# A change to a kernel

A Trainium2 kernel in Tile. Each change is traced through the code before it is run; then its result is given, and at the end why.

## The inputs

From the reference program:

~~~python
D_MODEL = 1024
BATCH = 1
SEQ = 1024
DEPTH = 1
MLSTM_HEADS = 4
MLSTM_HEAD_DIM = 256
MLSTM_WIDTH = MLSTM_HEADS * MLSTM_HEAD_DIM
CONV_WIDTH = 4
CHUNK = 64
POOL_WINDOWS = (2, 4, 8, 16)
POOL_GROUPS = len(POOL_WINDOWS)
POOL_GROUP_DIM = 128
POOL_WIDTH = POOL_GROUPS * POOL_GROUP_DIM
N_BRANCHES = 2
D_FF = int(math.ceil((8 * D_MODEL / 3) / 256) * 256)
EPS = 1e-6
SPLIT_SIZES = (2 * MLSTM_WIDTH, MLSTM_WIDTH, MLSTM_WIDTH, MLSTM_HEADS, MLSTM_HEADS, POOL_WIDTH, N_BRANCHES * D_MODEL)
N_IN = sum(SPLIT_SIZES)
kernel_name = "hybrid_mlstm_pool_gated_block"
_drawn_inputs = setup_inputs
def setup_inputs(seed: int = 0) -> dict:
    key = jax.random.key(seed)
    ks = jax.random.split(key, 20)
    nrm = lambda k, shape, scale: jax.random.normal(k, shape, jnp.float32) * scale
    return {
        "x": nrm(ks[0], (BATCH, SEQ, D_MODEL), 1.0),
        "norm1_g": 1.0 + nrm(ks[1], (DEPTH, D_MODEL), 0.02),
        "w_in": nrm(ks[2], (DEPTH, D_MODEL, N_IN), D_MODEL ** -0.5),
        "conv_qk": nrm(ks[3], (DEPTH, CONV_WIDTH, 2 * MLSTM_WIDTH), CONV_WIDTH ** -0.5),
        "b_igate": nrm(ks[4], (DEPTH, MLSTM_HEADS), 0.1),
        "b_fgate": jnp.tile(jnp.linspace(3.0, 6.0, MLSTM_HEADS, dtype=jnp.float32)[None], (DEPTH, 1))
                   + nrm(ks[5], (DEPTH, MLSTM_HEADS), 0.1),
        "mh_norm_g": 1.0 + nrm(ks[6], (DEPTH, MLSTM_WIDTH), 0.02),
        "w_pool": nrm(ks[7], (DEPTH, POOL_GROUPS, POOL_GROUP_DIM, POOL_GROUP_DIM), POOL_GROUP_DIM ** -0.5),
        "pool_scale": 1.0 + nrm(ks[8], (DEPTH, POOL_WIDTH), 0.1),
        "w_branch_a": nrm(ks[9], (DEPTH, MLSTM_WIDTH, D_MODEL), MLSTM_WIDTH ** -0.5),
        "w_branch_b": nrm(ks[10], (DEPTH, POOL_WIDTH, D_MODEL), POOL_WIDTH ** -0.5),
        "b_gate": nrm(ks[11], (DEPTH, N_BRANCHES * D_MODEL), 0.01),
        "w_out": nrm(ks[12], (DEPTH, D_MODEL, D_MODEL), D_MODEL ** -0.5),
        "norm2_g": 1.0 + nrm(ks[13], (DEPTH, D_MODEL), 0.02),
        "w_ffn_gate": nrm(ks[14], (DEPTH, D_MODEL, D_FF), D_MODEL ** -0.5),
        "w_ffn_up": nrm(ks[15], (DEPTH, D_MODEL, D_FF), D_MODEL ** -0.5),
        "w_ffn_down": nrm(ks[16], (DEPTH, D_FF, D_MODEL), D_FF ** -0.5),
        "final_norm_g": 1.0 + nrm(ks[17], (D_MODEL,), 0.02),
    }
def setup_inputs(seed=0):
    import zlib
    import numpy as np
    out = dict(_drawn_inputs(seed))
    spreads = {}
    factors = {'norm1_g': 3.864,
     'b_igate': 64.0,
     'mh_norm_g': 8.0,
     'b_gate': 21.437,
     'norm2_g': 4.108,
     'final_norm_g': 8.251}
    for name, (base, spread) in spreads.items():
        noise = np.random.default_rng([zlib.crc32(name.encode()), seed]).standard_normal(out[name].shape)
        drawn = base * np.exp(spread * noise) if base else spread * noise
        out[name] = __import__('jax').numpy.asarray(drawn.astype(out[name].dtype))
    for name, factor in factors.items():
        out[name] = (out[name] * factor).astype(out[name].dtype)
    return out
~~~

## The kernel

This version passes the check below. Parts that the changes do not touch are left out, as marked.

~~~python
from contextlib import ExitStack
import concourse.bass as bass
import concourse.tile as tile
from concourse import mybir
from concourse._compat import with_exitstack
F32 = mybir.dt.float32
F32R = mybir.dt.float32r
AF = mybir.ActivationFunctionType
ALU = mybir.AluOpType
P = 128
S = 1024
D = 1024
KT = D // P
KH = KT // 2
NT = S // P
H = 4
DH = 256
CW = 4
WINDOWS = (2, 4, 8, 16)
PADW = 16
# ... lines 21 to 26 stand in the diff
C_ID, C_TRI, C_ONE, C_BIG, C_INV = 0, 128, 256, 384, 512
C_END = C_INV + 16
A_N1, A_CONV, A_MH, A_PS, A_BG, A_N2, A_NF, A_IF, A_BIF = 0, 8, 72, 80, 84, 100, 108, 116, 180
A_END = 188
# ... lines 31 to 43 stand in the diff
    nc.sync.dma_start(out=par, in_=params)
    nc.sync.dma_start(out=cst, in_=consts)
    ident = cst[:, C_ID:C_ID + P]
    tri = cst[:, C_TRI:C_TRI + P]
    ones = cst[:, C_ONE:C_ONE + P]
    bigm = cst[:, C_BIG:C_BIG + P]
    nhalf = const.tile([P, NT], F32, name="nhalf")
    nc.gpsimd.memset(nhalf, -0.5)
    rsb = const.tile([P, S], F32, name="rsb")
    rs1 = const.tile([P, NT], F32, name="rs1")
    enm = const.tile([P, NT, H], F32, name="enm")
    cd = const.tile([P, NT, NT, H], F32, name="cd")
    z_d = dram.tile([Z_END, P, S], F32, name="z_d")
    x2_d = dram.tile([KT, P, S], F32, name="x2_d")
    g_d = dram.tile([NFF, P, S], F32, name="g_d")
    r_d = dram.tile([H, S], F32, name="r_d")
    def col(base, j):
# ... lines 61 to 68 stand in the diff
        return raw[:, :n]
    def split(hi, lo, src):
        nc.scalar.copy(out=hi, in_=src)
        nc.vector.tensor_sub(out=lo, in0=src, in1=hi.bitcast(F32))
    def parts(pl, tag, src, name):
        hi = pl.tile([P, S], F32R, tag=tag, name=name + "h")
        lo = pl.tile([P, S], F32R, tag=tag, name=name + "l")
        n = src.shape[-1]
        split(hi[:, :n], lo[:, :n], src)
        return hi, lo
    def mm3(out, l, r, start, stop, resume=False):
        nc.tensor.matmul(out, lhsT=l[0], rhs=r[0], start=start, stop=False, skip_group_check=resume)
        nc.tensor.matmul(out, lhsT=l[0], rhs=r[1], start=False, stop=False, skip_group_check=resume)
        nc.tensor.matmul(out, lhsT=l[1], rhs=r[0], start=False, stop=stop, skip_group_check=resume)
    def project(wt, act, nk=KT, w0=0):
        ps = [bank() for _ in range(2)]
        for k in range(nk):
            l = [w[:, w0 + k * P:w0 + (k + 1) * P] for w in wt]
            r = [act(k, half) for half in range(2)]
            for a, b in ((0, 0), (0, 1), (1, 0)):
                for half in range(2):
                    nc.tensor.matmul(
                        ps[half], lhsT=l[a], rhs=r[half][b],
# ... lines 92 to 98 stand in the diff
        (b11, b12), (b21, b22) = halves(lo_k), halves(hi_k)
        d1, d3 = df
        operand(T["b11"][kp], b11)
        operand(T["b21"][kp], b21)
        operand(T["b22"][kp], b22)
        nc.vector.tensor_sub(out=d1, in0=b12, in1=b11)
        operand(T["d1"][kp], d1)
        nc.vector.tensor_sub(out=d3, in0=b22, in1=b12)
        operand(T["d3"][kp], d3)
        nc.vector.tensor_sub(out=d1, in0=b22, in1=d1)
        operand(T["d2"][kp], d1)
        nc.vector.tensor_sub(out=d3, in0=d1, in1=b21)
        operand(T["d4"][kp], d3)
    def strassen(T, sp, sfp, r0, r1, o1, o2):
        (a11, a12), (a21, a22) = halves(r0), halves(r1)
        sf = sfp.tile([P, 2, 512], F32, tag="sf", name="sf")
        s1, s2 = sf[:, 0, :], sf[:, 1, :]
        def op(src):
            t = sp.tile([P, 2, 512], F32R, tag="s", name="s")
            operand(t, src)
            return t
        def product(ps, a, b, start):
            for kp in range(KH):
                l = [a[:, i, kp * P:(kp + 1) * P] for i in range(2)]
                r = [T[b][kp][:, i, :] for i in range(2)]
                mm3(ps, l, r, start and kp == 0, kp == KH - 1, True)
        A, B, C = bank(), bank(), bank()
        w11 = op(a11)
        product(A, w11, "b11", True)
        nc.scalar.copy(out=o1[0], in_=A)
        nc.vector.tensor_add(out=s1, in0=a21, in1=a22)
        w = op(s1)
        product(C, w, "d1", True)
        nc.scalar.copy(out=o2[1], in_=C)
        nc.vector.tensor_sub(out=s2, in0=s1, in1=a11)
        w = op(s2)
        product(A, w, "d2", False)
        nc.scalar.copy(out=o1[1], in_=A)
        w = op(a12)
        product(B, w, "b21", True)
# ... lines 139 to 141 left out
        product(A, w, "d3", False)
        nc.vector.tensor_add(out=o2[1], in0=A, in1=o2[1])
        nc.vector.tensor_sub(out=s2, in0=a12, in1=s2)
        w = op(s2)
        product(C, w, "b22", False)
        nc.vector.tensor_add(out=o1[1], in0=C, in1=o1[1])
        t = sp.tile([P, 2, 512], F32R, tag="s", name="s")
        nc.scalar.activation(out=t[:, 0, :], in_=a22, func=AF.Copy, scale=-1.0)
        nc.vector.scalar_tensor_tensor(out=t[:, 1, :], in0=a22, scalar=-1.0, in1=t[:, 0, :].bitcast(F32), op0=ALU.mult, op1=ALU.subtract)
        product(A, t, "d4", False)
        return A
    def inverse_rms(pl, ss, rs):
        n = ss.shape[-1]
        ms = pl.tile([P, n], F32, tag="ms", name="ms")
        nc.vector.tensor_scalar(out=ms, in0=ss, scalar1=1.0 / D, scalar2=EPS, op0=ALU.mult, op1=ALU.add)
        nc.gpsimd.tensor_tensor(out=rs, in0=ms, in1=nhalf[:, 0:n], op=ALU.pow)
    def along_rows(dst, rs, diag, n):
# ... lines 159 to 177 stand in the diff
        T = {b: [tp.tile([P, 2, 512], F32R, name=f"z{b}{k}") for k in range(KH)] for b in OPS}
# ... lines 179 to 185 stand in the diff
                nc.sync.dma_start(out=t, in_=xt[k])
                nc.vector.tensor_scalar_mul(out=t, in0=t, scalar1=col(A_N1, k))
                xg[k] = t
            for k in (kp, kp + KH):
                for half in range(2):
                    nc.tensor.matmul(
                        gps[half][0:8, :], lhsT=par[:, A_IF + 8 * k:A_IF + 8 * k + 8], rhs=halves(xg[k])[half],
                        start=k == 0, stop=k == KT - 1)
            t = sp.tile([P, 2, 512], F32R, tag="s", name="b12")
            operand(t, halves(xg[kp])[1])
            b12.append(t)
            df = sfp.tile([P, 2, 512], F32, tag="sf", name="df")
            combine(T, kp, xg[kp], xg[kp + KH], (df[:, 0, :], df[:, 1, :]))
        wt = [parts(sp, "s", w, "wv") for w in (w0, w1)]
        o = [etile(), etile()]
        pss = [[bank() for _ in range(2)] for _ in range(2)]
        for kp in range(KH):
            for i in range(2):
                k = kp + i * KH
                act = ((T["b11"], b12), (T["b21"], T["b22"]))[i]
                for f in range(2):
                    for half in range(2):
                        l = [w[:, k * P:(k + 1) * P] for w in wt[f]]
                        r = [act[half][kp][:, a, :] for a in range(2)]
                        mm3(pss[f][half], l, r, k == 0, k == KT - 1)
        for f in range(2):
            for half in range(2):
                nc.scalar.copy(out=o[f][:, half * 512:(half + 1) * 512], in_=pss[f][half])
            nc.sync.dma_start(out=z_d[Z_V + f], in_=o[f][:, :S])
        ss = sm.tile([P, NT], F32, name="ss1")
        for t in range(NT):
            r = etile()[:, :S]
            nc.sync.dma_start(out=r, in_=x[t * P:(t + 1) * P, :])
            nc.scalar.activation(out=r, in_=r, func=AF.Square, accum_out=ss[:, t:t + 1])
        inverse_rms(sm, ss, rs1)
        along_rows(rsb, rs1, etile(), NT)
        rsb2 = halves(rsb)
        def gates():
            grow = etile()[0:8, :S]
            for half in range(2):
                nc.vector.tensor_mul(out=halves(grow)[half], in0=gps[half][0:8, :], in1=rsb2[half][0:8, :])
            ps = bank()
            for t in range(NT):
                nc.tensor.transpose(out=ps[:, t * 8:(t + 1) * 8], in_=grow[:, t * P:(t + 1) * P], identity=cst[0:8, C_ID:C_ID + 8])
            gsb = ps[:, 0:NT * 8].rearrange("p (t e) -> p t e", e=8)
            fb = sm.tile([P, NT, H], F32, name="fb")
            li = sm.tile([P, NT, H], F32, name="li")
            for hh in range(H):
                nc.vector.tensor_scalar(out=li[:, :, hh], in0=gsb[:, :, hh], scalar1=col(A_BIF, hh), scalar2=None, op0=ALU.add)
                nc.vector.tensor_scalar(out=fb[:, :, hh], in0=gsb[:, :, H + hh], scalar1=col(A_BIF, H + hh), scalar2=None, op0=ALU.add)
            ab = sm.tile([P, NT, H], F32, name="ab")
            nc.vector.scalar_tensor_tensor(out=ab, in0=fb, scalar=-1.0, in1=fb, op0=ALU.mult, op1=ALU.min)
            nc.scalar.activation(out=ab, in_=ab, func=AF.Exp)
            nc.scalar.activation(out=ab, in_=ab, func=AF.Ln, bias=1.0)
            lf = sm.tile([P, NT, H], F32, name="lf")
            nc.vector.scalar_tensor_tensor(out=lf, in0=fb, scalar=0.0, in1=ab, op0=ALU.min, op1=ALU.subtract)
            lf2 = lf.rearrange("p t h -> p (t h)")
            ps = bank()
            nc.tensor.matmul(ps[:, 0:32], lhsT=tri, rhs=lf2, start=True, stop=True)
            nc.tensor.matmul(ps[:, 32:64], lhsT=ones, rhs=lf2, start=True, stop=True)
            for t in range(NT):
                nc.tensor.matmul(ps[0:H, 64 + t:65 + t], lhsT=lf[:, t, :], rhs=ones[:, 0:1], start=True, stop=True)
            bt = sm.tile([P, NT, H], F32, name="bt")
            nc.vector.tensor_copy(out=bt.rearrange("p t h -> p (t h)"), in_=ps[:, 0:32])
            bs = sm.tile([P, NT, H], F32, name="bs")
            nc.vector.tensor_copy(out=bs.rearrange("p t h -> p (t h)"), in_=ps[:, 32:64])
            brow = sm.tile([H, NT], F32, name="brow")
            nc.vector.tensor_copy(out=brow, in_=ps[0:H, 64:64 + NT])
            nc.vector.tensor_sub(out=cd[:, 0], in0=li, in1=bt)
            for d in range(1, NT):
                nc.vector.tensor_add(out=cd[:, d, 0:NT - d], in0=cd[:, d - 1, 0:NT - d], in1=bs[:, d - 1:NT - 1])
            crow = etile()[0:H, :S]
            for half in range(2):
                ps = bank()
                for i in range(4):
                    nc.tensor.transpose(out=ps[0:H, i * P:(i + 1) * P], in_=cd[:, 0, 4 * half + i, :], identity=ident)
                nc.vector.tensor_copy(out=halves(crow)[half], in_=ps[0:H, :])
            rrow = etile()[0:H, :S]
            mp = sm.tile([H, NT + 1], F32, name="mp")
            nc.vector.memset(mp[:, 0:1], 0.0)
            for t in range(NT):
                sl = slice(t * P, (t + 1) * P)
                nc.vector.tensor_tensor_scan(out=rrow[:, sl], data0=crow[:, sl], data1=crow[:, sl], initial=mp[:, t:t + 1], op0=ALU.max, op1=ALU.max)
                nc.vector.tensor_add(out=mp[:, t + 1:t + 2], in0=rrow[:, (t + 1) * P - 1:(t + 1) * P], in1=brow[:, t:t + 1])
            nc.sync.dma_start(out=r_d[:, :], in_=rrow)
            ps = bank()
            for t in range(NT):
                nc.tensor.transpose(out=ps[:, t * H:(t + 1) * H], in_=rrow[:, t * P:(t + 1) * P], identity=cst[0:H, C_ID:C_ID + H])
            enm2 = enm.rearrange("p t h -> p (t h)")
            nc.vector.tensor_add(out=enm2, in0=ps[:, 0:32], in1=bt.rearrange("p t h -> p (t h)"))
            nc.scalar.activation(out=enm2, in_=enm2, func=AF.Exp, scale=-1.0)
        def z_pair(j, pad=0, normal=True):
            o1, o2 = etile(), etile()
            h1, h2 = halves(o1[:, pad:pad + S]), halves(o2[:, pad:pad + S])
            last = strassen(T, sp, sfp, load(w_fm[j]), load(w_fm[j + 1]), h1, h2)
            if not normal:
                nc.scalar.copy(out=h2[0], in_=last)
                return o1, o2
            for i in range(2):
                nc.vector.tensor_mul(out=h1[i], in0=h1[i], in1=rsb2[i])
            nc.vector.tensor_mul(out=h2[1], in0=h2[1], in1=rsb2[1])
            nc.vector.tensor_mul(out=h2[0], in0=last, in1=rsb2[0])
            return o1, o2
        def values(j):
            for i, o in enumerate(z_pair(j, normal=False)):
                nc.sync.dma_start(out=z_d[j + i], in_=o[:, :S])
        def conv_silu(j):
            for i, pre in enumerate(z_pair(j, CW - 1)):
                nc.vector.memset(pre[:, 0:CW - 1], 0.0)
                acc = etile()[:, :S]
                w = [col(A_CONV, 4 * (j + i) + c) for c in range(CW)]
                nc.vector.tensor_scalar_mul(out=acc, in0=pre[:, 0:S], scalar1=w[0])
                for c in range(1, CW):
                    nc.vector.scalar_tensor_tensor(out=acc, in0=pre[:, c:c + S], scalar=w[c], in1=acc, op0=ALU.mult, op1=ALU.add)
                nc.scalar.activation(out=acc, in_=acc, func=AF.Silu)
                nc.sync.dma_start(out=z_d[j + i], in_=acc)
        def sigmoid(j):
            for i, o in enumerate(z_pair(j)):
                o = o[:, :S]
                bias = col(A_BG, j + i - Z_GA) if j >= Z_GA else 0.0
                nc.scalar.activation(out=o, in_=o, func=AF.Sigmoid, bias=bias)
                nc.sync.dma_start(out=z_d[j + i], in_=o)
        def pooling(j, wpl):
            for i, pb in enumerate(z_pair(j, PADW)):
                g = j - Z_P + i
# ... lines 311 to 313 left out
                for d in range(g + 1):
                    sh = 1 << d
                    n = etile()
                    nc.vector.memset(n[:, 0:PADW], 0.0)
                    nc.vector.tensor_add(out=n[:, PADW:], in0=s[:, PADW:], in1=s[:, PADW - sh:SLOT - sh])
                    s = n
                po = etile()[:, :S]
                nc.vector.tensor_mul(out=po[:, :w], in0=s[:, PADW:PADW + w], in1=cst[:, C_INV:C_INV + w])
                nc.vector.tensor_sub(out=po[:, :w], in0=po[:, :w], in1=pb[:, PADW:PADW + w])
                nc.vector.scalar_tensor_tensor(out=po[:, w:], in0=s[:, PADW + w:], scalar=1.0 / w, in1=pb[:, PADW + w:], op0=ALU.mult, op1=ALU.subtract)
                pt = parts(sp, "s", po, "po")
                ps = project(wpl, lambda k, half: [halves(a)[half] for a in pt], nk=1, w0=g * P)
                for half in range(2):
                    nc.scalar.activation(out=halves(po)[half], in_=ps[half], func=AF.Copy, scale=col(A_PS, g))
                nc.sync.dma_start(out=z_d[j + i], in_=po)
        conv_silu(Z_Q)
        conv_silu(Z_K)
        gates()
        for h in range(1, H):
            values(Z_V + 2 * h)
            conv_silu(Z_Q + 2 * h)
            conv_silu(Z_K + 2 * h)
        for h in range(H):
            sigmoid(Z_O + 2 * h)
        wpl = parts(sp, "s", load(w_pool, 512), "wpl")
        for g in range(2):
            pooling(Z_P + 2 * g, wpl)
# ... lines 341 to 386 stand in the diff
                pl = pp.tile([P, 512], F32R, tag="p", name="pl")
                for i in range(2):
                    for jj in range(2):
                        blk, cl = 2 * p + i, 2 * c + jj
# ... lines 391 to 397 stand in the diff
                            nc.scalar.activation(out=o, in_=o, func=AF.Exp, scale=-1.0)
                        else:
                            nc.scalar.activation(out=o, in_=uu, func=AF.Exp, bias=b, scale=-1.0)
                for sl in ((slice(0, 512),) if p < c else (slice(0, 256), slice(384, 512))):
                    nc.vector.scalar_tensor_tensor(out=dt[:, sl], in0=ps[:, sl], scalar=DH ** -0.5, in1=dt[:, sl], op0=ALU.mult, op1=ALU.mult)
# ... lines 403 to 475 stand in the diff
            nc.vector.tensor_mul(out=t, in0=ps[half], in1=t)
            nc.vector.tensor_add(out=t, in0=t, in1=halves(gb)[half])
            split(halves(hi)[half], halves(lo)[half], t)
        mg.append((hi, lo))
    c2.close()
    with ExitStack() as c5:
        tp = pool(c5, "tf", 1)
        T = {b: [tp.tile([P, 2, 512], F32R, name=f"f{b}{k}") for k in range(KH - 1)] for b in OPS}
        with ExitStack() as c6:
            xp = pool(c6, "xp", 3)
            dfp = pool(c6, "dfp", 1)
            sq = dfp.tile([P, S], F32, name="sq")
            pending = None
            for n, j in enumerate(a + b for a in range(KH) for b in (0, KH)):
                wo = parts(wp, "w", load(w_out[j]), "wo")
                xj = load(xt[j])
                ps = project(wo, lambda k, half: [halves(a)[half] for a in mg[k]])
                for half in range(2):
                    t = halves(xj)[half]
                    nc.vector.tensor_add(out=t, in0=ps[half], in1=t)
                nc.sync.dma_start(out=x2_d[j], in_=xj)
                xs = xp.tile([P, S], F32, tag="xs", name="xs")
                if n == 0:
                    nc.scalar.activation(out=sq, in_=xj, func=AF.Square)
                else:
                    nc.scalar.activation(out=xs, in_=xj, func=AF.Square)
                    nc.vector.tensor_add(out=sq, in0=sq, in1=xs)
                nc.vector.tensor_scalar_mul(out=xs, in0=xj, scalar1=col(A_N2, j))
                if j < KH:
                    pending = xs
                    continue
                if j == KT - 1:
                    break
                df = dfp.tile([P, 2, 512], F32, tag="df", name="df")
                combine(T, j - KH, pending, xs, (df[:, 0, :], df[:, 1, :]))
            c3.close()
            sm = pool(c5, "smf", 1, "right")
            tq = pool(c5, "tq", 1, "right")
            for b in OPS:
                T[b].append(tq.tile([P, 2, 512], F32R, name=f"f{b}{KH - 1}"))
            df = dfp.tile([P, 2, 512], F32, tag="df", name="df")
            combine(T, KH - 1, pending, xs, (df[:, 0, :], df[:, 1, :]))
# ... lines 518 to 526 stand in the diff
            u1 = strassen(T, sp, sfp, load(w_gate[j]), load(w_up[j]), halves(o1), halves(o2))
            for z, u, r in ((z2, u2, rsb2[1]), (z1, u1, rsb2[0])):
                nc.vector.tensor_mul(out=z, in0=z, in1=r)
                nc.scalar.activation(out=z, in_=z, func=AF.Silu)
                nc.vector.tensor_mul(out=z, in0=z, in1=r)
# ... lines 532 to 564 stand in the diff
                else:
                    sq = sm.tile([P, 512], F32, tag="sq", name="sq")
                    nc.scalar.activation(out=sq, in_=r, func=AF.Square)
                    nc.vector.tensor_add(out=acc, in0=acc, in1=sq)
            rs = sm.tile([P, 4], F32, tag="rs", name="rs3")
            inverse_rms(sm, token_sums(acc, 4), rs)
            along_rows(halves(rsb)[half], rs, acc, 4)
            for j in range(KT):
                nc.vector.scalar_tensor_tensor(out=x3[j], in0=x3[j], scalar=col(A_NF, j), in1=halves(rsb)[half], op0=ALU.mult, op1=ALU.mult)
                nc.sync.dma_start(out=out[j, :, hs], in_=x3[j])
def _columns(w, np):
    r, c = w.shape
    return np.ascontiguousarray(w.reshape(r // P, P, c // P, P).transpose(2, 1, 0, 3).reshape(c // P, P, r))
def _constants(np):
    c = np.zeros((P, C_END), np.float32)
    c[:, C_ID:C_ID + P] = np.eye(P, dtype=np.float32)
    c[:, C_TRI:C_TRI + P] = np.triu(np.ones((P, P), np.float32))
    c[:, C_ONE:C_ONE + P] = 1.0
    c[:, C_BIG:C_BIG + P] = np.tril(np.full((P, P), BIG, np.float32), -1)
    c[:, C_INV:C_INV + 16] = 1.0 / np.arange(1, 17, dtype=np.float32)
    return c
def kernel(**inputs):
    import numpy as np
    import concourse.bacc as bacc
    from concourse.bass_utils import run_bass_kernel_spmd
    a = {n: np.asarray(v) for n, v in inputs.items()}
    w_in = a["w_in"][0]
    fm = np.concatenate([w_in[:, 0:4096], w_in[:, 4104:6664]], axis=1)
    w_if = w_in[:, 4096:4104].reshape(KT, P, 8).transpose(1, 0, 2).reshape(P, 64)
    b_if = np.broadcast_to(np.concatenate([a["b_igate"][0], a["b_fgate"][0]]), (P, 8))
    col = lambda v: v.reshape(-1, P).T
    conv = a["conv_qk"][0].reshape(CW, 16, P).transpose(2, 1, 0).reshape(P, 64)
    arrays = {
        "x": a["x"][0],
        "xt": a["x"][0].T.reshape(KT, P, S),
        "consts": _constants(np),
        "params": np.concatenate([
            col(a["norm1_g"][0]), conv, col(a["mh_norm_g"][0]), col(a["pool_scale"][0]), col(a["b_gate"][0]),
            col(a["norm2_g"][0]), col(a["final_norm_g"]), w_if, b_if], axis=1),
        "w_fm": _columns(fm, np),
        "w_pool": a["w_pool"][0].transpose(1, 0, 2).reshape(P, 512),
        "w_a": _columns(a["w_branch_a"][0], np),
        "w_b": _columns(a["w_branch_b"][0], np).reshape(4, 2, P, 512).transpose(0, 2, 1, 3).reshape(4, P, 1024),
# ... lines 608 to 614 stand in the diff
    for name, v in arrays.items():
        v = np.ascontiguousarray(v)
        feed[f"in_{name}"] = v
        args.append(nc.dram_tensor(f"in_{name}", v.shape, mybir.dt.from_np(v.dtype), kind="ExternalInput").ap())
    args.append(nc.dram_tensor("out_0", (KT, P, S), F32, kind="ExternalOutput").ap())
    with tile.TileContext(nc, schedule_with_timeline_sim=True) as tc:
        tile_hybrid_block(tc, *args)
    r = run_bass_kernel_spmd(nc, [feed], core_ids=[0])
    return np.ascontiguousarray(r.results[0]["out_0"].reshape(D, S).T).reshape(1, S, D)
~~~

## The check

Each version is built for the chip and then run in the instruction-level simulator with its race detector on. The run must end, and the outputs must be finite and agree with the reference within bounds. A version can fail by a data race, a semaphore race, a deadlock, NaN or inf, wrong values, a read of memory that it has not written, or a refusal by the build. The simulator fills memory that was never written with NaN and refuses most reads of bytes that still belong to an earlier tile. Tile gives a tile its slot at its first write; tiles of one tag take their slots in the order in which the code first writes them, while other ready work may be reordered; a deadlock over slots is found when the kernel is built. The race detector takes semaphore waits and drains, with what follows from them, as order. Queue order serves between TensorE's matmuls and transposes, except in the row-tile case below; on another engine it does not order a compute instruction's write after an earlier compute instruction's read, whatever the distance. It also counts as data races, when nothing orders them, two engines on one PSUM bank and 32-partition quadrant, reads included; two matmuls from different row tiles of one tiling mode into one bank and quadrant; and two Pool instructions in which different Q7 cores both read or both write the same 16 partitions, the cores being counted from each operand's start partition. A wait on an engine's compute instruction covers its earlier compute instructions. Most reads of SBUF or PSUM bytes last written under another tensor's name are refused, padding included.

## Change 1, to the kernel above

~~~diff
--- before.py
+++ after.py
@@ -21,6 +21,7 @@
 DFF = 2816
 NFF = DFF // P
 EPS = 1e-6
+YB = (1, 2, 4, 5, 7, 8, 10, 11)
 VW = DH + 2
 SLOT = PADW + S
 BIG = 1.0e30
@@ -31,13 +32,13 @@
 Z_Q, Z_K, Z_V, Z_O, Z_P, Z_GA, Z_GB = 0, 8, 16, 24, 32, 36, 44
 Z_END = 52
 @with_exitstack
-def tile_hybrid_block(ctx, tc, x, xt, consts, params, w_fm, w_pool, w_a, w_b, w_out, w_gate, w_up, w_down, out):
+def tile_hybrid_block(ctx, tc, x, xt, consts, params, w_fm, w_pool, w_a, w_b, w_out, w_gate, w_up, w_down, w_downc, out):
     nc = tc.nc
     def pool(stack, name, bufs, side="left"):
         return stack.enter_context(tc.tile_pool(name=name, bufs=bufs, side=side, reuse_waits="tile"))
     const = pool(ctx, "const", 1)
     rawp = pool(ctx, "rawp", 4)
-    psp = ctx.enter_context(tc.tile_pool(name="psp", bufs=8, space=bass.MemoryType.PSUM))
+    psp = ctx.enter_context(tc.tile_pool(name="psp", bufs=6, space=bass.MemoryType.PSUM))
     dram = ctx.enter_context(tc.tile_pool(name="dram", bufs=1, space=bass.MemoryType.DRAM))
     cst = const.tile([P, C_END], F32, name="cst")
     par = const.tile([P, A_END], F32, name="par")
@@ -61,8 +62,8 @@
         return par[:, base + j:base + j + 1]
     def halves(t):
         return [t[:, 0:512], t[:, 512:1024]]
-    def bank():
-        return psp.tile([P, 512], F32, tag="mm", name="mm")
+    def bank(tag="mm"):
+        return psp.tile([P, 512], F32, tag=tag, name=tag, bufs=6 if tag == "mm" else 2)
     def load(src, n=S):
         raw = rawp.tile([P, SLOT], F32, tag="raw", name="raw")
         nc.sync.dma_start(out=raw[:, :n], in_=src)
@@ -92,7 +93,7 @@
                         start=(k == 0 and (a, b) == (0, 0)), stop=(k == nk - 1 and a == 1),
                     )
         return ps
-    OPS = ("b11", "b21", "b22", "d1", "d2", "d3", "d4")
+    OPS = ("b11", "d1", "d2", "b21", "d3", "b22", "d4")
     def operand(dst, src):
         split(dst[:, 0, :], dst[:, 1, :], src)
     def combine(T, kp, lo_k, hi_k, df):
@@ -159,19 +160,19 @@
         for t in range(n):
             nc.vector.tensor_scalar_mul(out=diag[:, t * P:(t + 1) * P], in0=ident, scalar1=rs[:, t:t + 1])
         for i in range(n // 4):
-            ps = bank()
+            ps = bank("aux")
             nc.tensor.matmul(ps, lhsT=ones, rhs=diag[:, i * 512:(i + 1) * 512], start=True, stop=True)
             nc.scalar.copy(out=dst[:, i * 512:(i + 1) * 512], in_=ps)
     def token_sums(sq, n):
-        ps = bank()
+        ps = bank("aux")
         for t in range(n):
             nc.tensor.matmul(ps[:, t:t + 1], lhsT=sq[:, t * P:(t + 1) * P], rhs=ones[:, 0:1], start=True, stop=True)
         return ps[:, 0:n]
     with ExitStack() as c1:
         tp = pool(c1, "tz", 1)
-        sp = pool(c1, "sz", 12, "right")
+        sp = pool(c1, "sz", 9, "right")
         sfp = pool(c1, "sfz", 1, "right")
-        ev = pool(c1, "evz", 7, "right")
+        ev = pool(c1, "evz", 9, "right")
         sm = pool(c1, "smz", 1, "right")
         def etile():
             return ev.tile([P, SLOT], F32, tag="e", name="e")
@@ -179,7 +180,7 @@
         w0, w1 = load(w_fm[Z_V]), load(w_fm[Z_V + 1])
         xg = {}
         b12 = []
-        gps = [bank() for _ in range(2)]
+        gps = [bank("aux") for _ in range(2)]
         for kp in range(KH):
             for k in (kp, kp + KH):
                 t = etile()[:, :S]
@@ -341,46 +342,58 @@
         for j in range(KT):
             sigmoid(Z_GA + 2 * j)
     c2 = ctx.enter_context(ExitStack())
-    big = pool(c2, "big", 20)
+    big = pool(c2, "big", 10)
     c3 = ctx.enter_context(ExitStack())
     wp = pool(c3, "wp", 4, "right")
-    yaT = {}
+    ya = []
     with ExitStack() as c4:
-        qkp = pool(c4, "qkp", 9)
-        vp = pool(c4, "vp", 1)
+        kp_ = pool(c4, "kp", 6)
+        qp = pool(c4, "qp", 3)
+        vp = pool(c4, "vp", 6)
+        rc = pool(c4, "rc", 7)
         pp = pool(c4, "pp", 8)
         t1 = pool(c4, "t1", 1)
         t2 = pool(c4, "t2", 2)
-        v_hi = vp.tile([P, NT, VW], F32R, name="v_hi")
-        v_lo = vp.tile([P, NT, VW], F32R, name="v_lo")
-        pad = t1.tile([P, NT, 4], F32, name="pad")
+        pad = t1.tile([P, 2, 2, 2], F32, name="pad")
         nc.vector.memset(pad, 0.0)
-        nc.vector.memset(pad[:, :, 0:1], 1.0)
-        nc.vector.tensor_copy(out=v_hi[:, :, DH:VW], in_=pad[:, :, 0:2])
-        nc.vector.tensor_copy(out=v_lo[:, :, DH:VW], in_=pad[:, :, 2:4])
-        def values(h):
-            raw = [load(z_d[Z_V + 2 * h + f]) for f in range(2)]
-            for tt in range(NT // 2):
+        nc.vector.memset(pad[:, 0, :, 0:1], 1.0)
+        def chunk(base, h, c):
+            t = rc.tile([P, 2, 256], F32, tag="rc", name="rc")
+            nc.sync.dma_start(out=t, in_=z_d[base + 2 * h:base + 2 * h + 2, :, c * 256:(c + 1) * 256].rearrange("i p n -> p i n"))
+            return t
+        def feature_parts(pl, tag, src):
+            t = pl.tile([P, 2, 2, 256], F32R, tag=tag, name=tag)
+            split(t[:, 0], t[:, 1], src)
+            return t
+        def prepare(h, c):
+            it = {"k": feature_parts(kp_, "k", chunk(Z_K, h, c)), "q": feature_parts(qp, "q", chunk(Z_Q, h, c))}
+            u = t1.tile([P, 256], F32, tag="u", name="u", bufs=3)
+            nc.sync.dma_start(out=u, in_=r_d[h, c * 256:(c + 1) * 256].partition_broadcast(P))
+            it["u"] = u
+            raw = chunk(Z_V, h, c)
+            v = vp.tile([P, 2, 2, VW], F32R, tag="v", name="v")
+            nc.vector.tensor_copy(out=v[:, :, :, DH:VW], in_=pad)
+            ps = bank("aux")
+            for i in range(2):
+                for f in range(2):
+                    nc.tensor.transpose(out=ps[:, i * 256 + f * P:i * 256 + (f + 1) * P], in_=raw[:, f, i * P:(i + 1) * P], identity=ident)
+            for i in range(2):
+                src, sc = ps[:, i * 256:(i + 1) * 256], rs1[:, 2 * c + i:2 * c + i + 1]
+                hi, lo = v[:, 0, i, 0:DH], v[:, 1, i, 0:DH]
+                nc.scalar.activation(out=hi, in_=src, func=AF.Copy, scale=sc)
+                nc.vector.scalar_tensor_tensor(out=lo, in0=src, scalar=sc, in1=hi.bitcast(F32), op0=ALU.mult, op1=ALU.subtract)
+            it["v"] = v
+            return it
+        def scores(h, c, its):
+            pairs = []
+            q, u = its[c]["q"], its[c]["u"]
+            for p in range(c + 1):
+                k = its[p]["k"]
                 ps = bank()
                 for i in range(2):
-                    t = 2 * tt + i
-                    for f in range(2):
-                        nc.tensor.transpose(out=ps[:, i * 256 + f * P:i * 256 + (f + 1) * P], in_=raw[f][:, t * P:(t + 1) * P], identity=ident)
-                src = ps.rearrange("p (i d) -> p i d", i=2)
-                hi, lo = (v[:, 2 * tt:2 * tt + 2, 0:DH] for v in (v_hi, v_lo))
-                for i in range(2):
-                    t = 2 * tt + i
-                    nc.scalar.activation(out=hi[:, i, :], in_=src[:, i, :], func=AF.Copy, scale=rs1[:, t:t + 1])
-                    nc.vector.scalar_tensor_tensor(out=lo[:, i, :], in0=src[:, i, :], scalar=rs1[:, t:t + 1], in1=hi[:, i, :].bitcast(F32), op0=ALU.mult, op1=ALU.subtract)
-        def scores(h, c, q, k, u):
-            pairs = []
-            for p in range(c + 1):
-                ps = bank()
-                for i in range(2):
-                    blk = 2 * p + i
                     for dk in range(2):
-                        l = [a[:, blk * P:(blk + 1) * P] for a in k[dk]]
-                        r = [a[:, c * 256:(c + 1) * 256] for a in q[dk]]
+                        l = [k[:, a, dk, i * P:(i + 1) * P] for a in range(2)]
+                        r = [q[:, a, dk, :] for a in range(2)]
                         mm3(ps[:, i * 256:(i + 1) * 256], l, r, dk == 0, dk == 1)
                 dt = t2.tile([P, 512], F32, tag="dt", name="dt")
                 ph = pp.tile([P, 512], F32R, tag="p", name="ph")
@@ -391,7 +404,7 @@
                         if blk > cl:
                             continue
                         o = dt[:, i * 256 + jj * P:i * 256 + (jj + 1) * P]
-                        uu = u[:, cl * P:(cl + 1) * P]
+                        uu = u[:, jj * P:(jj + 1) * P]
                         b = cd[:, cl - blk, blk, h:h + 1]
                         if blk == cl:
                             nc.vector.scalar_tensor_tensor(out=o, in0=uu, scalar=b, in1=bigm, op0=ALU.subtract, op1=ALU.add)
@@ -403,73 +416,82 @@
                     split(ph[:, sl], pl[:, sl], dt[:, sl])
                 pairs.append((ph, pl))
             return pairs
-        def attend(h, c, pairs, sigo):
-            hm = []
+        def attend(h, c, pairs, its):
             ss = t2.tile([P, 2], F32, tag="ss", name="ss")
+            rd = t2.tile([P, 2], F32, tag="rd", name="rd")
+            avs = []
             for jj in range(2):
                 cl = 2 * c + jj
                 av = bank()
                 for blk in range(cl + 1):
                     o = (blk % 2) * 256 + jj * P
                     l = [a[:, o:o + P] for a in pairs[blk // 2]]
-                    mm3(av[:, :VW], l, [v_hi[:, blk, :], v_lo[:, blk, :]], blk == 0, blk == cl)
-                rd = t2.tile([P, 1], F32, tag="rd", name="rd")
-                nc.vector.tensor_scalar(out=rd, in0=av[:, DH:DH + 1], scalar1=-1.0, scalar2=enm[:, cl, h:h + 1], op0=ALU.mult, op1=ALU.max)
-                nc.vector.tensor_max(out=rd, in0=av[:, DH:DH + 1], in1=rd)
-                nc.vector.reciprocal(out=rd, in_=rd)
-                hf = t2.tile([P, DH], F32, tag="hf", name="hf", bufs=3)
-                nc.vector.tensor_scalar_mul(out=hf, in0=av[:, :DH], scalar1=rd)
+                    v = its[blk // 2]["v"]
+                    mm3(av[:, :VW], l, [v[:, a, blk % 2, :] for a in range(2)], blk == 0, blk == cl)
+                r = rd[:, jj:jj + 1]
+                nc.vector.tensor_scalar(out=r, in0=av[:, DH:DH + 1], scalar1=-1.0, scalar2=enm[:, cl, h:h + 1], op0=ALU.mult, op1=ALU.max)
+                nc.vector.tensor_max(out=r, in0=av[:, DH:DH + 1], in1=r)
+                nc.vector.reciprocal(out=r, in_=r)
                 junk = t2.tile([P, DH], F32, tag="hj", name="hj", bufs=1)
-                nc.scalar.activation(out=junk, in_=hf, func=AF.Square, accum_out=ss[:, jj:jj + 1])
-                hm.append(hf)
+                nc.scalar.activation(out=junk, in_=av[:, :DH], func=AF.Square, scale=r, accum_out=ss[:, jj:jj + 1])
+                avs.append(av)
             ms = t2.tile([P, 2], F32, tag="ms", name="ms")
             nc.vector.tensor_scalar(out=ms, in0=ss, scalar1=1.0 / DH, scalar2=EPS, op0=ALU.mult, op1=ALU.add)
             rs = t2.tile([P, 2], F32, tag="rs", name="rs")
             nc.gpsimd.tensor_tensor(out=rs, in0=ms, in1=nhalf[:, 0:2], op=ALU.pow)
-            tr = bank()
+            nc.vector.tensor_mul(out=rs, in0=rs, in1=rd)
+            tr = bank("aux")
             for jj in range(2):
-                nc.vector.tensor_scalar_mul(out=hm[jj], in0=hm[jj], scalar1=rs[:, jj:jj + 1])
+                hf = t2.tile([P, DH], F32, tag="hf", name="hf")
+                nc.scalar.activation(out=hf, in_=avs[jj][:, :DH], func=AF.Copy, scale=rs[:, jj:jj + 1])
                 for f in range(2):
-                    nc.tensor.transpose(out=tr[:, f * 256 + jj * P:f * 256 + (jj + 1) * P], in_=hm[jj][:, f * P:(f + 1) * P], identity=ident)
+                    nc.tensor.transpose(out=tr[:, f * 256 + jj * P:f * 256 + (jj + 1) * P], in_=hf[:, f * P:(f + 1) * P], identity=ident)
             sl = slice(c * 256, (c + 1) * 256)
+            o = chunk(Z_O, h, c)
             for f in range(2):
-                j = 2 * h + f
-                ya = t2.tile([P, 256], F32, tag="ya", name="ya")
                 nc.vector.scalar_tensor_tensor(
-                    out=ya, in0=tr[:, f * 256:(f + 1) * 256], scalar=col(A_MH, j), in1=sigo[f][:, sl], op0=ALU.mult, op1=ALU.mult)
-                split(yaT[j][0][:, sl], yaT[j][1][:, sl], ya)
-        ybT = [parts(big, "b", load(z_d[Z_P + g]), "yb") for g in range(4)]
-        for h in range(H):
-            q, k = ([parts(qkp, "qk", load(z_d[b + 2 * h + f]), "qk") for f in range(2)] for b in (Z_Q, Z_K))
-            values(h)
-            u = t1.tile([P, S], F32, tag="u", name="u")
-            nc.sync.dma_start(out=u, in_=r_d[h].partition_broadcast(P))
-            sigo = []
-            for f in range(2):
-                so = t1.tile([P, S], F32, tag=f"so{f}", name="so")
-                nc.sync.dma_start(out=so, in_=z_d[Z_O + 2 * h + f])
-                sigo.append(so)
-                yaT[2 * h + f] = tuple(big.tile([P, S], F32R, tag="b", name=n) for n in ("yah", "yal"))
-            prev = scores(h, 0, q, k, u)
-            for c in range(4):
-                nxt = scores(h, c + 1, q, k, u) if c < 3 else None
-                attend(h, c, prev, sigo)
-                prev = nxt
-            for jj in range(2):
-                j = 2 * h + jj
-                if jj == 0:
-                    wb = parts(wp, "w", load(w_b[h]), "wb")
-                gb = load(z_d[Z_GB + j])
-                ps = project(wb, lambda k, half: [halves(a)[half] for a in ybT[k]], nk=4, w0=jj * 512)
-                for half in range(2):
-                    nc.vector.tensor_mul(out=halves(gb)[half], in0=ps[half], in1=halves(gb)[half])
-                nc.sync.dma_start(out=z_d[Z_GB + j], in_=gb)
+                    out=o[:, f, :], in0=tr[:, f * 256:(f + 1) * 256], scalar=col(A_MH, 2 * h + f), in1=o[:, f, :], op0=ALU.mult, op1=ALU.mult)
+            split(ya[h][0][:, :, sl], ya[h][1][:, :, sl], o)
+        ybT = []
+        def second_branch_operands():
+            for g in range(4):
+                t = big.tile([P, 2, S], F32R, tag="b", name="yb")
+                operand(t, load(z_d[Z_P + g]))
+                ybT.append(t)
+        def second_branch(j):
+            if j % 2 == 0:
+                second_branch.w = parts(wp, "w", load(w_b[j // 2]), "wb")
+            gb = load(z_d[Z_GB + j])
+            ps = project(second_branch.w, lambda k, half: [halves(ybT[k][:, a, :])[half] for a in range(2)], nk=4, w0=(j % 2) * 512)
+            for half in range(2):
+                nc.vector.tensor_mul(out=halves(gb)[half], in0=ps[half], in1=halves(gb)[half])
+            nc.sync.dma_start(out=z_d[Z_GB + j], in_=gb)
+        items = [(h, c) for h in range(H) for c in range(4)]
+        its = {}
+        def prepare_item(n):
+            if n < len(items):
+                h, c = items[n]
+                its.setdefault(h, []).append(prepare(h, c))
+        prepare_item(0)
+        second_branch_operands()
+        prepare_item(1)
+        ps = scores(0, 0, its[0])
+        todo = list(range(KT))
+        for n, (h, c) in enumerate(items):
+            prepare_item(n + 2)
+            if c == 0:
+                ya.append(tuple(big.tile([P, 2, S], F32R, tag="b", name=nm) for nm in ("yah", "yal")))
+            nxt = scores(*items[n + 1], its[items[n + 1][0]]) if n + 1 < len(items) else None
+            attend(h, c, ps, its[h])
+            ps = nxt
+            if n in YB:
+                second_branch(todo.pop(0))
     mgp = pool(c3, "mgp", 16, "right")
     mg = []
     for j in range(KT):
         wa = parts(wp, "w", load(w_a[j]), "wa")
         ga, gb = load(z_d[Z_GA + j]), load(z_d[Z_GB + j])
-        ps = project(wa, lambda k, half: [halves(a)[half] for a in yaT[k]])
+        ps = project(wa, lambda k, half: [halves(a[:, k % 2, :])[half] for a in ya[k // 2]])
         hi, lo = (mgp.tile([P, S], F32R, tag="m", name=n) for n in ("mgh", "mgl"))
         for half in range(2):
             t = halves(ga)[half]
@@ -518,9 +540,9 @@
             rs = sm.tile([P, NT], F32, name="rs2")
             inverse_rms(sm, token_sums(sq, NT), rs)
             along_rows(rsb, rs, sq, NT)
-        sp = pool(c5, "sf", 12, "right")
+        sp = pool(c5, "sf", 9, "right")
         sfp = pool(c5, "sff", 1, "right")
-        ev = pool(c5, "evf", 6, "right")
+        ev = pool(c5, "evf", 8, "right")
         for j in range(NFF):
             o1, o2 = (ev.tile([P, SLOT], F32, tag="e", name="e")[:, :S] for _ in range(2))
             (z1, z2), (_, u2) = halves(o1), halves(o2)
@@ -532,33 +554,42 @@
                 nc.vector.tensor_mul(out=z, in0=u, in1=z)
             nc.sync.dma_start(out=g_d[j], in_=o1)
     with ExitStack() as c7:
-        gp = pool(c7, "gp", 27)
-        dp = pool(c7, "dp", 12)
+        dp = pool(c7, "dp", 6)
+        gp = pool(c7, "gp", 6)
         x3p = pool(c7, "x3p", 1)
         sm = pool(c7, "smd", 2)
+        gp1 = pool(c7, "gp1", NFF, "right")
         for half in range(2):
             hs = slice(half * 512, (half + 1) * 512)
-            gT = []
-            for k in range(0, NFF, 2):
-                raw = rawp.tile([P, SLOT], F32, tag="raw", name="raw")[:, :S].rearrange("p (i n) -> p i n", i=2)
-                nc.sync.dma_start(out=raw, in_=g_d[k:k + 2, :, hs].rearrange("i p n -> p i n"))
-                for i in range(2):
-                    t = gp.tile([P, 2, 512], F32R, tag="g", name="g")
-                    operand(t, raw[:, i, :])
-                    gT.append(t)
+            def hidden(k):
+                raw = load(g_d[k, :, hs], 512)
+                t = (gp1 if half else gp).tile([P, 2, 512], F32R, tag="g", name="g")
+                operand(t, raw)
+                return t
+            ps = {}
+            if half == 0:
+                ps = {j: bank("mm" if j < 6 else "aux") for j in range(KT)}
+                for k in range(NFF):
+                    w = parts(dp, "d", load(w_down[k]), "wd")
+                    g = hidden(k)
+                    for j in range(KT):
+                        mm3(ps[j], [a[:, j * P:(j + 1) * P] for a in w], [g[:, a, :] for a in range(2)], k == 0, k == NFF - 1)
+            else:
+                gT = [hidden(k) for k in range(NFF)]
             x3 = []
             acc = sm.tile([P, 512], F32, tag="acc", name="acc")
             for j in range(KT):
-                ps = bank()
-                for k0 in range(0, NFF, 8):
-                    n = min(8, NFF - k0)
-                    w = parts(dp, "d", load(w_down[j, :, k0 * P:(k0 + n) * P], n * P), "wd")
-                    for i in range(n):
-                        k = k0 + i
-                        mm3(ps, [a[:, i * P:(i + 1) * P] for a in w], [gT[k][:, a, :] for a in range(2)], k == 0, k == NFF - 1)
+                if half == 1:
+                    ps[j] = bank()
+                    for k0 in range(0, NFF, 8):
+                        n = min(8, NFF - k0)
+                        w = parts(dp, "d", load(w_downc[j, :, k0 * P:(k0 + n) * P], n * P), "wd")
+                        for i in range(n):
+                            k = k0 + i
+                            mm3(ps[j], [a[:, i * P:(i + 1) * P] for a in w], [gT[k][:, a, :] for a in range(2)], k == 0, k == NFF - 1)
                 r = x3p.tile([P, 512], F32, name=f"x3_{half}_{j}")
                 nc.sync.dma_start(out=r, in_=x2_d[j, :, hs])
-                nc.vector.tensor_add(out=r, in0=ps, in1=r)
+                nc.vector.tensor_add(out=r, in0=ps[j], in1=r)
                 x3.append(r)
                 if j == 0:
                     nc.scalar.activation(out=acc, in_=r, func=AF.Square)
@@ -608,7 +639,8 @@
         "w_out": _columns(a["w_out"][0], np),
         "w_gate": _columns(a["w_ffn_gate"][0], np),
         "w_up": _columns(a["w_ffn_up"][0], np),
-        "w_down": _columns(a["w_ffn_down"][0], np),
+        "w_down": a["w_ffn_down"][0].reshape(NFF, P, D),
+        "w_downc": _columns(a["w_ffn_down"][0], np),
     }
     nc = bacc.Bacc("TRN2", target_bir_lowering=False, num_devices=1, dynamic_dma_scratch_size=1024)
     feed, args = {}, []
~~~

### Trace

**Step 1. The hunks in order.**
- `YB`: the item numbers after which a second-branch projection is issued.
- Signature: `w_downc` is added. `psp` goes from 8 to 6 bufs.
- `bank(tag)`: tag "mm" gets 6 slots and tag "aux" gets 2.
- `OPS`: the order of names only.
- `along_rows` and `token_sums` take "aux" banks. `sz` goes 12 to 9, `evz` 7 to 9.
- `gps` takes two "aux" banks.
- Attention: per-chunk tiles k, q, v, u, rc. `big` holds 10 tiles of [P,2,S]. `prepare`, `scores` and `attend` are rewritten, and transposes go to "aux".
- Branch a: `project` reads `ya[k // 2][:, k % 2, :]`.
- FFN: `sf` 12 to 9, `evf` 6 to 8.
- Down projection: half 0 accumulates in 8 banks over k, half 1 goes column by column with `w_downc`.
- Host: `w_down` becomes row blocks, and `w_downc` holds the old layout.

**Step 2. PSUM totals.** `bufs=6 if tag == "mm" else 2` gives 6 + 2 = 8 tiles of 512 fp32, which is 2 KiB or one bank each. The Trainium skill gives 8 banks per partition, so the split fills PSUM exactly. A third "aux" tile must therefore take over one of the first two "aux" slots.

**Step 3. Space in c1.** Changed pools: before, 12·4096 + 7·4160 = 78272 bytes; after, 9·4096 + 9·4160 = 74304. It shrinks. At the start `sz` holds four `b12` tiles and four `wt` tiles, 8 of 9, so the ring itself does not block there.

**Step 4. Who holds "aux" in c1?** In code order:
- `gps = [bank("aux") for _ in range(2)]`, first written by the gate matmuls at kp = 0, k = 0: half 0 writes `gps[0][0:8, :]` and half 1 writes `gps[1][0:8, :]`. Both aux slots are now taken.
- The accumulation runs k = 0, 4, 1, 5, 2, 6, 3, 7, with `start=k == 0, stop=k == KT - 1`. No reader of `gps` has appeared by k = 7.
- `pss` takes four "mm" banks, which leaves "aux" untouched.
- `inverse_rms(sm, ss, rs1)` uses no bank.
- `along_rows(rsb, rs1, etile(), NT)`: n = 8, so `for i in range(n // 4)` makes two trips, each with `ps = bank("aux")` and a matmul that is the tile's first write. These are the third and fourth "aux" tiles.

Question: are the two `gps` slots released before that third first write?

**Step 5. The readers of `gps`.** The only one printed is in `gates()`: `nc.vector.tensor_mul(out=halves(grow)[half], in0=gps[half][0:8, :], in1=rsb2[half][0:8, :])`. A slot is released only after all accessors of its tile, so `gps[0]` is held until the half 0 multiply is done, and `gps[1]` until the half 1 multiply is done.

`rsb2 = halves(rsb)`, and `rsb` is written in this phase only by `nc.scalar.copy(out=dst[:, i * 512:(i + 1) * 512], in_=ps)` inside that `along_rows`. For i = 0, `ps` is the third "aux" tile.

The chain is:
- third aux tile's matmul needs a slot, so `gps[0]` must be released (or `gps[1]`);
- release of `gps[0]` needs the half 0 multiply in `gates`;
- that multiply needs `rsb[:, 0:512]`;
- that needs the i = 0 copy, which needs the third aux tile's matmul.

Taking `gps[1]` instead does not open the chain: its multiply needs `rsb[:, 512:1024]`, from the i = 1 copy of the fourth aux tile, which is written after the third.

**Step 6. Can another order break it?** Work may be reordered, but the reader of `gps` has a true data dependence on `rsb`. It cannot move before the copy. The first writes of "aux" follow code order, with `gps` written before `along_rows`. The tag "mm" has its own six slots and lends none. Before the change, `gps` and `along_rows` drew from one ring of eight, where the two held banks left six; the split removes exactly that room. `gates()` is also called after two `conv_silu` calls, and their `z_pair` results multiply by `rsb2`, so they stand behind the same copy. The cycle is closed on every schedule.

**Step 7. Attention space.** Base: const about 8176 and rawp 16640. Then big 10·8192 = 81920, wp 16384, kp 24576, qp 12288, vp 6·4128 = 24768, rc 7·2048 = 14336, pp 16384, t1 32 + 3·1024 = 3104, t2 4096 + 2048 + 1024 + eight small tiles at 32 = 7424. The sum is 226000. The chip has 229376 active bytes per partition; less a 1024-byte scratch, as `dynamic_dma_scratch_size=1024` suggests, that is 228352. It fits, with 2352 to spare, so no space refusal precedes the cycle.

**Step 8. Attention rings, briefly.** `kp` and `vp` hold 6. At the last chunk of a head, 4 tiles of that head are live, plus up to two prepared ahead for the next: 6. "aux" serves `prepare` and `attend` one bank each, with readers that need no further "aux". `big` holds 4 `yb` and 4·2 `ya` tiles, 12 requests on 10 slots: head 3's pair is needed at n = 12. `YB` has eight entries, the last 11, so the last `second_branch` is issued after item 11 and frees the `yb` slots before it.

**Step 9. Down projection.** Half 0 holds six "mm" and two "aux" banks. `token_sums` follows all eight `tensor_add` readers of `ps[j]`, so it can get a slot. `w_down[k]` is [128, 1024], and its slice `j * P` is a valid lhsT. `w_downc` stands in the same place in the signature and in `arrays`.

**Step 10. Weighing.** One fault was found and it is certain: the third "aux" tile waits for `gps`, whose readers wait for that tile's own result. Slot cycles are found when the kernel is built, so nothing executes before it. The forecast is a deadlock over PSUM slots.

Verdict before the run: it deadlocks (chance of passing: 3 in 100).

### Result

The version deadlocked.

~~~text
DeadlockException: Deadlock detected!
Tile sf_937 (needed by I-957, InstTensorTensor from kernel.py::130) is waiting for a slot of tag 'sf' (without tag= or offset=, a tile's tag is its name) of pool 'sfz' (bufs=1); all of that tag's slots are held by sf_809.
Tile aux_410 (needed by I-411, InstMatmult from kernel.py::164) is waiting for a slot of tag 'aux' (without tag= or offset=, a tile's tag is its name) of pool 'psp' (bufs=2); all of that tag's slots are held by aux_127, aux_128.
Tile raw_1080 (needed by I-1081, InstDMACopy from kernel.py::69) is waiting for a slot of tag 'raw' (without tag= or offset=, a tile's tag is its name) of pool 'rawp' (bufs=4); all of that tag's slots are held by raw_1078, raw_807, raw_933, raw_935.
Tile s_897 (needed by I-898, InstTensorCopy from kernel.py::72) is waiting for a slot of tag 's' (without tag= or offset=, a tile's tag is its name) of pool 'sz' (bufs=9); all of that tag's slots are held by s_605, s_638, s_655, s_671, s_813, s_830, s_847, s_863, s_880.
If the tiles on a line above must be live at the same time, raise bufs= for their tag or give some of them another tag.
  line 652, in kernel: with tile.TileContext(nc, schedule_with_timeline_sim=True) as tc:
~~~

## Trying a fix

Step 5 found this cycle. `aux_410`, needed by `I-411` at `kernel.py::164`, is its third "aux" tile; `aux_127` and `aux_128` are the two `gps` banks. The `sf`, `s` and `raw` lines are stalled followers. A repair must take `gps` out of "aux", here by `bank()`.

~~~diff
--- before.py
+++ after.py
@@ -181,5 +181,5 @@
         xg = {}
         b12 = []
-        gps = [bank("aux") for _ in range(2)]
+        gps = [bank() for _ in range(2)]
         for kp in range(KH):
             for k in (kp, kp + KH):
~~~

With "aux" empty, `along_rows` can fill `rsb` and `gates` can release `gps`. The new load on "mm" is 2 `gps` plus 4 `pss` banks, exactly 6; the `pss` copies need no other bank. Then `strassen` finds 4 slots for its 3 banks. PSUM stays at 8 banks and SBUF is unchanged. Attention is untested, with 8 `pp` slots and 2352 bytes spare by step 7, and is the main remaining risk. Chance of passing: 85 in 100.

The patched version passed the check.

The pass bears out the cause and the count of 6 "mm" banks; the patched version was not run on a chip. The patch cures the fault for the check and keeps the split. It gives up two "mm" slots until `gates()` reads `gps`. "A repair must take `gps` out of "aux"" is too strong: the code shows another place, `ps = bank("aux")` in `along_rows`, which could draw on "mm"; no run tested that.

## Why change 1 failed

The rule is Tile's: a slot frees only after all accessors of its tile. The holders that the message names agree with it. The slots of a ring may therefore not all be held by tiles whose last readers wait for a value made through a later tile of the same ring. In the earlier kernel these lines drew on eight slots of one tag, so the two held banks left six.

On a chip. The build stops while the instructions are being ordered, so no program exists and nothing reaches a chip.

The trace in hindsight. Steps 4 to 6 decided it, and they hold: the third "aux" write waits for `gps`, and the reader of `gps` waits for that write's result.

Recounted, step 7 comes to 226016 bytes once `par` is padded from 752 to 768, which leaves 2336 under its limit. The 12 requests on 10 `big` slots of step 8 hold. Step 7 rested its limit of 228352 on a guess about `dynamic_dma_scratch_size=1024`. The patched version leaves the attention pools, the six "mm" and two "aux" slots and the `w_downc` loop as they are. Its pass supports what steps 7, 8 and 9 conclude, for the build and the simulator, without proving that limit. The trace named no second fault, and the run showed none.

To carry over. When a shared PSUM tag is split into smaller rings, list for each new tag the tiles that stay held, and check whether their last readers need a value made through a later tile of that same tag, and whether the tag has a slot left for that tile.
